# A change to a kernel

A Trainium2 kernel in Tile. Each change is traced through the code before it is run; then its result is given, and at the end why.

## The inputs

From the reference program:

~~~python
D_MODEL = 1024
BATCH = 1
SEQ = 1024
DEPTH = 1
DEC_BATCH = 8
DEC_SEQ = 1
PAST_LEN = 4096
PAGE_SIZE = 128
GLA_HEADS = 4
GLA_DK = 64
GLA_DV = 128
GLA_GATE_RANK = 16
GLA_GATE_NORM = 16.0
GLA_CHUNK = 64
MLA_HEADS = 4
MLA_NOPE = 128
MLA_ROPE = 64
MLA_V = 128
MLA_Q_RANK = 256
MLA_KV_RANK = 128
ROPE_THETA = 10000.0
Q_BLOCK = 128
MLA_SCALE = 1.0 / math.sqrt(MLA_NOPE + MLA_ROPE)
D_FF = 2816
EPS = 1e-6
GLA_WIDTH = GLA_HEADS * GLA_DV
MLA_WIDTH = MLA_HEADS * MLA_V
MIX_WIDTH = GLA_WIDTH + MLA_WIDTH
IN_SPLITS = (GLA_HEADS * GLA_DK, GLA_HEADS * GLA_DK, GLA_WIDTH, GLA_WIDTH, GLA_GATE_RANK,
             MLA_Q_RANK, MLA_KV_RANK, MLA_ROPE)
IN_WIDTH = sum(IN_SPLITS)
kernel_name = "hymba_gla_mla_macaron_step"
_first_inputs = setup_inputs
_narrow_inputs = setup_inputs
~~~

The reference program's inputs, by name, type and shape:

~~~text
x_prompt: float32 [1, 1024, 1024]
x_sample: float32 [8, 1, 1024]
cache_kv: float32 [1, 320, 128, 128]
cache_pe: float32 [1, 320, 128, 64]
state_gla: float32 [1, 8, 4, 64, 128]
page_table: int32 [8, 32]
ffn1_norm_w: float32 [1, 1024]
ffn1_w_gate: float32 [1, 1024, 2816]
ffn1_w_up: float32 [1, 1024, 2816]
ffn1_w_down: float32 [1, 2816, 1024]
mix_norm_w: float32 [1, 1024]
w_in: float32 [1, 1024, 2000]
gla_w_a_up: float32 [1, 16, 256]
gla_b_a: float32 [1, 256]
gla_norm_w: float32 [1, 128]
mla_q_norm_w: float32 [1, 256]
mla_w_uq: float32 [1, 256, 768]
mla_kv_norm_w: float32 [1, 128]
mla_w_uk: float32 [1, 128, 4, 128]
mla_w_uv: float32 [1, 128, 4, 128]
w_out: float32 [1, 1024, 1024]
ffn2_norm_w: float32 [1, 1024]
ffn2_w_gate: float32 [1, 1024, 2816]
ffn2_w_up: float32 [1, 1024, 2816]
ffn2_w_down: float32 [1, 2816, 1024]
final_norm_w: float32 [1024]
~~~

## The kernel

This version passes the check below. Parts that the changes do not touch are left out, as marked.

~~~python
import math
from contextlib import ExitStack
import numpy as np
import concourse.bass as bass
import concourse.tile as tile
from concourse import mybir
from concourse._compat import with_exitstack
F32 = mybir.dt.float32
F32R = mybir.dt.float32r
BF = mybir.dt.bfloat16
I32 = mybir.dt.int32
U8 = mybir.dt.uint8
AF = mybir.ActivationFunctionType
OP = mybir.AluOpType
AX = mybir.AxisListType
PSUM = bass.MemoryType.PSUM
DRAM = bass.MemoryType.DRAM
P = 128
D = 1024
KD = D // P
SEQ = 1024
NS = 8
T = SEQ + NS
BL = 260
# ... lines 25 to 27 left out
NP = FF // P // 2
# ... lines 29 to 31 left out
PAST = 4096
NPOOL = 320
NEG = -1.0e30
COL_Q, COL_K, COL_V, COL_G, COL_A, COL_CQ, COL_CKV, COL_KPE = 0, 256, 512, 1024, 1536, 1552, 1808, 1936
# ... lines 36 to 63 left out
def hybrid_step(ctx: ExitStack, tc: tile.TileContext, I, O, C):
    nc = tc.nc
    V, S, PE, GP = nc.vector, nc.scalar, nc.tensor, nc.gpsimd
    ld = nc.sync
    def pool(name, bufs=1, **kw):
# ... lines 69 to 74 left out
    def split(out_h, out_l, src, eng=V):
        S.activation(out_h, src, AF.Copy)
        eng.tensor_sub(out_l, src, out_h)
    def mm3(ps, pairs):
        n = 3 * len(pairs)
        i = 0
        for wh, wl, xh, xl in pairs:
            for w_, x_ in ((wh, xh), (wh, xl), (wl, xh)):
                PE.matmul(ps, w_, x_, start=i == 0, stop=i == n - 1)
                i += 1
    const = ctx.enter_context(tc.tile_pool(name="const", bufs=1))
    dram = ctx.enter_context(tc.tile_pool(name="dram", bufs=1, space=DRAM))
    ident = const.tile([P, P], F32, name="ident")
# ... lines 88 to 103 left out
    def sumsq(acc, sqp, src, m, n, eng=None):
# ... lines 105 to 111 left out
        ps = rbank()
# ... lines 113 to 120 left out
    def spread_all(R, r, sqp, L, scale=1.0):
# ... lines 122 to 128 left out
    def rstd(R, acc, sqp, s, inv_n, scale=1.0):
# ... lines 130 to 133 left out
    def spread(r, sqp, ps, n, scale=1.0):
# ... lines 135 to 139 left out
        raw = rawp.tile([P, KD, P], F32, name="raw", tag="raw")
# ... lines 141 to 145 left out
    N = [(cs.stop - cs.start) // 2 for cs in CH]
# ... lines 147 to 157 left out
                h, l = [pl.tile([P, 4, n], F32R, name=f"b{z}{i}", bufs=1) for z in "hl"]
# ... lines 159 to 178 left out
    def left_blocks(w, p, plain=False):
        raw = []
        for j in range(2):
            t = rawp.tile([P, 4, 2 * P], F32, name="raw", tag="raw")
# ... lines 183 to 195 left out
        s1, s2, s4 = [cr.tile([P, 4, P], F32, name="sl", tag="sl", bufs=3) for _ in range(3)]
# ... lines 197 to 212 left out
                p = pab.tile([P, 512], F32, name="pp", tag="pp")[:, :n]
# ... lines 214 to 234 left out
                p = pab.tile([P, 512], F32, name="pp", tag="pp")[:, :n]
# ... lines 236 to 238 left out
    def first_steps(wg, wu, B, k0, loaded, between=None):
# ... lines 240 to 250 left out
    KG = [list(range(k, min(k + 2, NP))) for k in range(0, NP, 2)]
    NT = N[0] + N[1]
# ... lines 253 to 263 left out
    def gate_up(wg, wu, B, k0, start, loaded):
        steps = [(p, (0, 1)) for p in range(k0, NP)] + [(p, (1,)) for p in range(k0)]
# ... lines 266 to 290 left out
    def down(Q, order, U, x, each, last_split):
# ... lines 292 to 295 left out
        def make(b, g):
            _, place, how = plan[b]
# ... lines 298 to 300 left out
        def load(b, g):
            i, place, _ = plan[b]
# ... lines 303 to 306 left out
            raw = rawp.tile([P, 2, NT], F32, name="traw", tag="raw")[:, :k]
# ... lines 308 to 316 left out
        steps = [(b, g) for b in range(7) for g in order]
        ahead = load(*steps[0])
        for n, (b, g) in enumerate(steps):
            i = plan[b][0]
            th, tl, ah, al = ahead
            if g == order[0]:
                c0b = [pab.tile([P, 512], F32, name="pp", tag="pp") for _ in range(2)]
                c1b = [pab.tile([P, 512], F32, name="pp", tag="pp") for _ in range(4)]
                bank = [[c0b[m // 2][:, m % 2 * 256:m % 2 * 256 + 256] for m in range(4)], [t[:, :N[1]] for t in c1b]]
# ... lines 326 to 329 left out
            for m in range(4):
                ms = slice(m * P, m * P + P)
                for kk in range(len(KG[g])):
                    first, last = g == order[0] and kk == 0, g == order[-1] and kk == len(KG[g]) - 1
# ... lines 334 to 369 left out
    rw_cm, rawp = pool("raw", 4, side="right")
# ... lines 371 to 377 left out
    tiles = [(t * P, P, I["x_prompt"][0, t * P:(t + 1) * P, :]) for t in range(8)] + [(SEQ, NS, I["x_sample"][:, 0, :])]
    xin = [xp.tile([P, D], F32, name=f"xin{i}", bufs=1) for i in range(9)]
    def fetch_x(i, t):
        n, src = tiles[i][1:]
# ... lines 382 to 403 left out
    def natural(c, q, ts):
        dgs = [token_factor(i, c) for i in ts]
        for hf in range(2):
            for i, dg in zip(ts, dgs):
# ... lines 408 to 416 left out
                for h in range(2):
                    a, e = max(o, h * N[c]), min(o + n, (h + 1) * N[c])
                    if a < e:
                        w_ = nw1[:, 4 * hf:4 * hf + 4].rearrange("p (m o) -> p m o", o=1).to_broadcast([P, 4, e - a])
# ... lines 421 to 446 left out
    def order(k0):
# ... lines 448 to 508 left out
        S.activation(hi, x, AF.Copy, scale=nwm[:, m:m + 1])
# ... lines 510 to 532 left out
        for _ in range(2 if b < 6 else 8):
# ... lines 534 to 558 left out
    for t_ in (qpp, qlp):
        GP.memset(t_, 0.0)
# ... lines 561 to 566 left out
    bb = gp.tile([P, 2, T], F32, name="bb")
    vn = gp.tile([P, 8, 512], F32, name="vn")
    psX_cm, psx = pool("psX", 1, space=PSUM)
    ps_cm, ps = pool("psA", 3, space=PSUM)
    psG_cm, psg = pool("psG", 2, space=PSUM)
    def bank(name="ps"):
        return ps.tile([P, 512], F32, name=name, tag="ps")
    rbank = bank
# ... lines 575 to 579 left out
    def win_weights(src):
        with tc.high_priority(offset=AHEAD):
            return (*wtile(src), src.shape[1])
    def win_tile(src, evict, wt=None, blocks=BLKS3):
        if wt is None:
            wt = win_weights(src)
        h, l, n = wt
        for s in blocks:
            p = mbank()[:, :s.stop - s.start]
            xh, xl = xparts(s)
            mm3(p[:n], [(h[:, k, :n], l[:, k, :n], xh[:, k], xl[:, k]) for k in range(KD)])
            with tc.high_priority(offset=AHEAD):
# ... lines 592 to 600 left out
    wt = [win_weights(w_in[:, c:c + P]) for c in (COL_CKV, COL_CQ)]
    for blocks in (BLKS[:2], BLKS[2:]):
# ... lines 603 to 605 left out
        for w_, ev in zip(wt, (ev_ckv, ev_cq(0))):
            win_tile(None, ev, w_, blocks)
    win_tile(w_in[:, COL_CQ + P:COL_CQ + 2 * P], ev_cq(1), blocks=BLKS)
    raw = rawp.tile([P, KD, P], F32, name="raw", tag="raw")
    ld.dma_start(raw[:, :, :64], w_in[:, COL_KPE:COL_KPE + 64].rearrange("(k p) f -> p k f", p=P))
    ld.dma_start(raw[:, :, 64:80], w_in[:, COL_A:COL_A + 16].rearrange("(k p) f -> p k f", p=P))
    wh = wp.tile([P, KD, P], F32R, name="wh", tag="wh")
    wl = wp.tile([P, KD, P], F32R, name="wl", tag="wl")
    with tc.high_priority(offset=AHEAD):
        split(wh[:, :, :80], wl[:, :, :80], raw[:, :, :80])
# ... lines 616 to 622 left out
    def ev_ka(p, s):
        n = s.stop - s.start
        V.tensor_mul(kraw[:, s], p[:64], R[:64, s])
        al = pr.tile([P, BL], F32, name="al", tag="al", bufs=1)
        V.tensor_mul(al[64:80, :n], p[64:80], R[64:80, s])
        for t in range(2):
            z = bank()
            PE.matmul(z[:, :n], wau[64:80, t * P:(t + 1) * P], al[64:80, :n], start=True, stop=True)
            a_ = le[:, t, s]
            V.tensor_scalar(a_, z[:, :n], ba[:, t:t + 1], None, op0=OP.add)
            V.tensor_scalar(bb[:, t, s], a_, 0.0, None, op0=OP.min)
            V.scalar_tensor_tensor(a_, bb[:, t, s], 2.0, a_, op0=OP.mult, op1=OP.subtract)
    win_tile(None, ev_ka, (wh, wl, 80), BLKS)
    S.activation(le, le, AF.Exp)
    S.activation(le, le, AF.Ln, bias=1.0)
    V.tensor_sub(bb, bb, le)
    for t in range(2):
        for c in range(8):
            cs = slice(c * P, (c + 1) * P)
            V.tensor_tensor_scan(bb[:, t, cs], ones, bb[:, t, cs], 0.0, op0=OP.mult, op1=OP.add)
    def store_tokens(src, w, s0, n, dst, keep=None):
        p = bank()
        PE.transpose(p[:n, :w], src[:w, s0:s0 + n], ident[:w, :w])
        o = keep if keep is not None else pr.tile([P, P], F32, name="o_", tag="o_")
        V.tensor_copy(o[:n, :w], p[:n, :w])
# ... lines 648 to 655 stand in the diff
        sw = pool_.tile([P, W], F32, name="sw", tag="sw", bufs=1)[:, :L]
        for r in range(0, n, 64):
            S.activation(sw[r:r + 32], src[r + 32:r + 64], AF.Copy)
            S.activation(sw[r + 32:r + 64], src[r:r + 32], AF.Copy)
        V.tensor_mul(sw[:n], sw[:n], sin)
        V.tensor_mul(dst, src, cos)
        V.tensor_add(dst, dst, sw[:n])
    lat = ckv
    kp = pr.tile([64, T], F32, name="kp", tag="kp", bufs=1)
    for s in BLKS:
        n = s.stop - s.start
        acc = pr.tile([P, BL], F32, name="acc", tag="acc")
        sumsq(acc, pr, ckv[:, s], 0, n)
        Rk = pr.tile([P, BL], F32, name="Rk", tag="Rk")
        rstd(Rk[:, :n], acc, pr, s, 1.0 / 128)
        acc = pr.tile([P, BL], F32, name="acc", tag="acc")
        for m in range(2):
            sumsq(acc, pr, cq[:, m, s], m, n)
        Rq = pr.tile([P, BL], F32, name="Rk", tag="Rk")
        rstd(Rq[:, :n], acc, pr, s, 1.0 / 256, scale=MLA_SCALE)
        V.scalar_tensor_tensor(lat[:, s], ckv[:, s], kvw[:, :1], Rk[:, :n], op0=OP.mult, op1=OP.mult)
        for m in range(2):
            V.scalar_tensor_tensor(cq[:, m, s], cq[:, m, s], qw[:, m:m + 1], Rq[:, :n], op0=OP.mult, op1=OP.mult)
    for s in BLKS:
        rope(pr, "ropew", kp[:, s], kraw[:, s], 64, s)
    latd = dram.tile([P, SEQ], F32, name="latd")
    kpd = dram.tile([64, SEQ], F32, name="kpd")
    ld.dma_start(latd, lat[:, :SEQ])
    qnd = dram.tile([P, 2, SEQ], F32, name="qnd")
    ld.dma_start(qnd, cq[:, :, :SEQ])
    ld.dma_start(kpd, kp[:, :SEQ])
    V.tensor_copy(lat_s, lat[:, SEQ:])
    V.tensor_copy(kp_s, kp[:64, SEQ:])
# ... lines 689 to 691 left out
    store_tokens(lat, P, SEQ, NS, O["new_kv_sample"][0, :, 0, :], keep=latn_s)
    store_tokens(kp, 64, SEQ, NS, O["new_pe_sample"][0, :, 0, :])
    w_uq, w_uk, w_uv = I["mla_w_uq"][0], I["mla_w_uk"][0], I["mla_w_uv"][0]
    wq = pr.tile([P, 2, 6, P], F32, name="wq", bufs=1)
    for k in range(2):
        src = w_uq[k * P:(k + 1) * P].rearrange("p (h d) -> p h d", h=4)
# ... lines 698 to 700 left out
    ld.dma_start(uk, w_uk)
    ss = slice(SEQ, T)
    qs_n = pr.tile([P, 6, NS], F32, name="qs_n", bufs=1)
    qrs = pr.tile([P, 2, NS], F32, name="qrs", bufs=1)
    p = bank().rearrange("p (h x) -> p h x", h=8)
# ... lines 706 to 709 left out
    for t in range(2):
        rope(pr, "ropew", qrs[:, t], qs_n[:, 4 + t], P, ss)
        for hh in range(2):
            a = slice(64 * hh, 64 * hh + 64)
            V.tensor_copy(qpp[:64, :, 2 * t + hh], qrs[a, t])
    for h in range(4):
        p = bank()
        PE.transpose(p[:, :P], uk[:, h], ident)
# ... lines 718 to 721 left out
    for t in range(2):
        win_tile(w_in[:, COL_Q + t * P:COL_Q + (t + 1) * P],
                 lambda p, s, t=t: V.scalar_tensor_tensor(q2[:, t, s], p, 0.125, R[:, s], op0=OP.mult, op1=OP.mult))
# ... lines 725 to 733 left out
    for t_ in qts + [qd] + sds + sts:
        GP.memset(t_, 0.0)
    J = 4
    NU = PAST // (P * J)
# ... lines 738 to 740 left out
    kb = const.tile([P, NU], I32, name="kb")
    ld.dma_start(kb, C["keybase"])
    idx = const.tile([P, NU, NS], I32, name="idx")
    for u in range(NU):
        V.tensor_scalar(idx[:, u], pt, P // J, None, op0=OP.mult)
# ... lines 746 to 752 left out
    def halves(ap, s):
        v_ = ap.rearrange("p t (n two s) -> p t n two s", two=2, s=s)
        return v_[:, :, :, 0, :], v_[:, :, :, 1, :]
    def levels(qr, st):
        hs = slice(qr * 256, qr * 256 + 256)
        B_, K_, Q_ = bb[:, :, hs], k2[:, :, hs], q2[:, :, hs]
        for li, sz in enumerate((64, 32, 16, 8, 4, 2, 1)):
# ... lines 760 to 776 left out
            for hh in range(2):
                pp = slice(64 * hh, 64 * hh + 64)
# ... lines 779 to 793 left out
        for t in range(2):
            for hh in range(2):
                pp = slice(64 * hh, 64 * hh + 64)
# ... lines 797 to 801 left out
    def gla_norm(src, n, gk, tag="on"):
        ss = gk.tile([P, 8], F32, name="gss", tag="gss")
        on = gk.tile([P, 4, P], F32, name="on", tag=tag, bufs=1)
# ... lines 805 to 818 left out
    def chunks(qr):
# ... lines 820 to 823 left out
        S.activation(qe, B_, AF.Exp, scale=1.0 / 16)
# ... lines 825 to 830 left out
        S.activation(ke, ke, AF.Exp, scale=1.0 / 16)
        (GP if qr < 2 else V).tensor_mul(ke, ke, k2[:, :, hs].rearrange("p t (c i) -> p t c i", i=P))
        for c in range(2):
            ch = qr * 2 + c
            cs = slice(c * P, (c + 1) * P)
            po = bank().rearrange("p (h v) -> p h v", h=4)
            for t in range(2):
# ... lines 838 to 847 left out
                for hh in range(2):
                    pp, vs = slice(64 * hh, 64 * hh + 64), slice(hh * P, (hh + 1) * P)
# ... lines 850 to 857 left out
    for c in range(2):
        vw = []
        for kg in range(2):
            raw = rawp.tile([P, 4, 256], F32, name="vraw", tag="raw")
# ... lines 862 to 868 left out
        for t in range(9):
# ... lines 870 to 874 left out
            for k in range(KD):
                h, l = vw[k // 4]
                for x_, w_ in ((xh, h), (xl, h), (xh, l)):
                    PE.matmul(p[:n, :256], x_[:, k], w_[:, k % 4, :], start=i == 0, stop=i == 3 * KD - 1)
                    i += 1
            cs = slice(c * 256, (c + 1) * 256)
            if t < 8:
                with tc.high_priority(offset=AHEAD):
                    S.activation(vn[:, t, cs], p[:, :256], AF.Copy, scale=rtok[:, t:t + 1])
            else:
                vs_ = gk.tile([NS, 256], F32, name="vs_", tag="on", bufs=NON)
                S.activation(vs_, p[:n, :256], AF.Copy, scale=rtok[:n, t:t + 1])
                ld.dma_start(vsd[:, cs], vs_)
    chunks(0)
    G = []
# ... lines 890 to 894 left out
    def gate(h):
        if h < 3:
            g = gk.tile([P, T], F32, name="G", tag="G", bufs=3)
            G.append({s.start: g[:, s] for s in BLKS3})
        else:
            G.append({s.start: gk.tile([P, 512], F32, name="G3", tag=t, bufs=b)[:, :s.stop - s.start]
# ... lines 901 to 908 left out
    S.activation(sm, bb[:, :, SEQ:], AF.Exp, scale=1.0 / 16)
    osn = gk.tile([P, 4, NS], F32, name="osn", bufs=1)
    for t in range(2):
        qp = gk.tile([P, NS, 2], F32, name="qp", tag="qp")
        GP.memset(qp, 0.0)
        for hh in range(2):
            pp = slice(64 * hh, 64 * hh + 64)
            V.tensor_copy(qp[pp, :, hh], q2[pp, t, SEQ:])
        po_ = bank().rearrange("p (b x) -> p b x", x=2)
        for b0 in range(0, NS, 4):
# ... lines 919 to 922 left out
            for hh in range(2):
                src = vsd[b0:b0 + 4, (2 * t + hh) * P:(2 * t + hh + 1) * P]
                ld.dma_start(vb[64 * hh:64 * hh + 64], src.rearrange("(o b) v -> o b v", o=1).to_broadcast([64, 4, P]))
            for b in range(4):
                k_ = k2[:, t, SEQ + b0 + b:SEQ + b0 + b + 1]
                V.tensor_scalar_mul(vb[:, b], vb[:, b], k_)
                V.scalar_tensor_tensor(S0[:, b], S0[:, b], sm[:, t, b0 + b:b0 + b + 1], vb[:, b], op0=OP.mult, op1=OP.add)
# ... lines 930 to 932 left out
    p = bank().rearrange("p (h v) -> p h v", h=4)
    for h in range(4):
        PE.transpose(p[:NS, h], osn[:, h], ident)
    p = gla_norm(p, NS, gk)
    S.activation(Y[:, :, SEQ:], p[:, :, :NS], AF.Copy, scale=gw[:, :1])
# ... lines 938 to 943 left out
    chunks(3)
    gate(3)
    gate_out()
    early_raw = []
    for srcs in ([qnd[:, 0]], [qnd[:, 1]], [latd], [kpd, kpd]):
        raw = rawp.tile([P, SEQ], F32, name="raw", tag="raw")
        w = P // len(srcs)
        for i, src in enumerate(srcs):
            ld.dma_start(raw[i * w:(i + 1) * w], src)
        early_raw.append(raw)
    close(wp_cm)
    close(x_cm)
    close(psW_cm)
    psD_cm, psd = pool("psD", 2, space=PSUM, side="right")
    def dbank(name="pd"):
        return psd.tile([P, 512], F32, name=name, tag="pd")
    ym_cm, ymp = pool("ymla", side="right")
    ym_h = ymp.tile([P, 4, T], F32R, name="ym_h")
# ... lines 962 to 969 stand in the diff
    qbp = ep.tile([P, NS, 2, 32], F32, name="qbp", bufs=1)
    dpT = ep.tile([P, J, 4, 32], F32, name="dpT", bufs=1)
    for t_ in (qbl, qbp, dpT):
        GP.memset(t_, 0.0)
    for dst, src, nb in ((qbl, qlp, 4), (qbp, qpp, 2)):
        for cb in range(nb):
            for a in range(4):
# ... lines 977 to 1028 stand in the diff
        for bi in range(4):
# ... lines 1030 to 1083 stand in the diff
    close(ps_cm)
    close(psX_cm)
    ps_cm, ps = pool("psA_", 2, space=PSUM)
    psB_cm, psc = pool("psB", 3, space=PSUM)
    psO_cm, pso = pool("psO", 1, space=PSUM)
    qn_cm, qnp = pool("qn")
    qn_h = qnp.tile([P, 2, SEQ], F32R, name="qn_h")
    qn_l = qnp.tile([P, 2, SEQ], F32R, name="qn_l")
    lat_h = qnp.tile([P, SEQ], F32R, name="lat_h")
    lat_l = qnp.tile([P, SEQ], F32R, name="lat_l")
    kp_h = qnp.tile([P, SEQ], F32R, name="kp_h")
    kp_l = qnp.tile([P, SEQ], F32R, name="kp_l")
    a_cm, ap_ = pool("attn", 2)
    for h_, l_, raw in zip((qn_h[:, 0], qn_h[:, 1], lat_h, kp_h), (qn_l[:, 0], qn_l[:, 1], lat_l, kp_l), early_raw):
        split(h_, l_, raw)
    causal = ap_.tile([P, P], F32, name="causal", bufs=1)
    ld.dma_start(causal, C["causal"])
    identb = ap_.tile([P, P], BF, name="identb", bufs=1)
    causalb = ap_.tile([P, P], BF, name="causalb", bufs=1)
    V.tensor_copy(identb, ident)
    V.tensor_copy(causalb, causal)
    QB = [slice(256 * m, 256 * m + 256) for m in range(4)]
    def uq_tile(srcs):
        raw = ap_.tile([P, 2, P], F32, name="uqr", tag="uqr", bufs=1)
        o = 0
        for src in srcs:
            n = src.shape[1]
            ld.dma_start(raw[:, :, o:o + n], src.rearrange("(k p) f -> p k f", p=P))
            o += n
        h = ap_.tile([P, 2, P], F32R, name="uqh", tag="uqh", bufs=1)
# ... lines 1114 to 1237 stand in the diff
    close(psO_cm)
    close(psB_cm)
    close(ps_cm)
    close(psD_cm)
    psW_cm, psw = pool("psW_", 2, space=PSUM, side="right")
    ps_cm, pab = pool("ps_", 6, space=PSUM)
    qp_cm, qp = pool("q_")
    cb_cm, cb0 = pool("blocks0_")
    xt_cm, xtp = pool("xT_")
    yg_cm, ygp = pool("yg_", side="right")
    wp_cm, wp = pool("wp_", 2, side="right")
    rbank = wbank
    yg_h = ygp.tile([P, 4, T], F32R, name="yg_h")
    yg_l = ygp.tile([P, 4, T], F32R, name="yg_l")
    x2d = [dram.tile([P, KD, 2 * N[c]], F32, name=f"x2d{c}") for c in range(2)]
    Rc = [xtp.tile([P, 520], F32, name=f"Rc{c}") for c in range(2)]
    for h in range(4):
        raw = rawp.tile([P, SEQ], F32, name="yraw", tag="raw")
        i, o = ((2, 0), (2, 256), (2, 512), (2, 768))[h]
        GP.tensor_copy(raw[:1, :1], f32(ym_h[:1, i, o:o + 1]))
        ld.dma_start(raw, ygs[:, h, :SEQ])
        split(yg_h[:, h, :SEQ], yg_l[:, h, :SEQ], raw)
    raw = rawp.tile([P, 4, NS], F32, name="yrs", tag="raw")
    ld.dma_start(raw, ygs[:, :, SEQ:])
    split(yg_h[:, :, SEQ:], yg_l[:, :, SEQ:], raw)
    def two(ap):
        return ap.rearrange("p (h t) -> p h t", h=2)
    def project(c):
        n = N[c]
        q4 = [halved(new_q()) for _ in range(2)]
        acc = xtp.tile([P, 520], F32, name="acc", tag="acc", bufs=1)
        for m in range(KD):
            with tc.high_priority(offset=AHEAD):
                wt = wtile(I["w_out"][0][:, m * P:(m + 1) * P])
            x = q4[m // 4][:, m % 4, :, :n]
            ld.dma_start(x, two(xsp[:, m, CH[c]]))
            for hs in ([slice(0, 2)] if c == 0 else [slice(0, 1), slice(1, 2)]):
                w_ = (hs.stop - hs.start) * n
                g = slice(CH[c].start + hs.start * n, CH[c].start + hs.stop * n)
                p = pbank()[:, :w_]
                mm3(p, [(wt[0][:, 4 + k], wt[1][:, 4 + k], ym_h[:, k, g], ym_l[:, k, g]) for k in range(4)]
                    + [(wt[0][:, k], wt[1][:, k], yg_h[:, k, g], yg_l[:, k, g]) for k in range(4)])
                xs = x[:, hs]
                pv = p.rearrange("p (h t) -> p h t", t=n)
                with tc.high_priority(offset=AHEAD):
# ... lines 1283 to 1286 left out
                else:
                    sq = wp.tile([P, 512], F32, name="sq", tag="sq", bufs=2)[:, :w_].rearrange("p (h t) -> p h t", t=n)
# ... lines 1289 to 1294 left out
        for m in range(KD):
            x = q4[m // 4][:, m % 4, :, :n]
            V.scalar_tensor_tensor(x, x, nw2[:, m:m + 1], two(Rc[c][:, :2 * n]), op0=OP.mult, op1=OP.mult)
# ... lines 1298 to 1311 left out
    def start2(i):
        nonlocal qa_cm, dn_cm, dn
        if i == NP:
# ... lines 1315 to 1317 left out
            quarter(Q2, qa, I["ffn2_w_down"][0], "a11", order(K2))
# ... lines 1319 to 1338 left out
    def half(c, t, hf, bank):
        n, o, _ = tokens_of(c, t)
# ... lines 1341 to 1344 left out
    def factor(a, b, r):
        V.tensor_add(r, a, b)
        V.tensor_scalar(r, r, 1.0 / D, EPS, op0=OP.mult, op1=OP.add)
        GP.tensor_tensor(r, r, mhalf[:r.shape[0], :1], op=OP.pow)
    def final(c, t):
# ... lines 1350 to 1352 left out
        pts = [half(c, t, hf, wbank) for hf in range(2)]
# ... lines 1354 to 1370 left out
    def final_first():
        pts, y0 = [], []
        def stats(i):
# ... lines 1374 to 1376 left out
            y0.append(tlp.tile([P, 512], F32, name=f"y0{i}", bufs=1))
# ... lines 1378 to 1380 left out
        for i, (c, t) in enumerate(ends):
            if i + 1 < len(ends):
                stats(i + 1)
            n, _, dst = tokens_of(c, t)
# ... lines 1385 to 1389 left out
    ready = [(0, 0), (0, 1), (1, 4), (1, 5)]
    def each2(b, g):
        if b in (4, 5):
            if left:
                c, m = left.pop(0)
                raw = rawp.tile([P, 2, 520], F32, name="xraw", tag="raw")[:, :, :2 * N[c]]
# ... lines 1396 to 1427 left out
def kernel(**inputs):
# ... lines 1429 to 1434 left out
    arrays, I, O, C = {}, {}, {}, {}
    for name in _INS:
        a = _np.ascontiguousarray(inputs[name])
        arrays[f"in_{name}_dram"] = a
        I[name] = nc.dram_tensor(f"in_{name}_dram", a.shape, _mybir.dt.from_np(a.dtype), kind="ExternalInput").ap()
# ... lines 1440 to 1443 left out
    for i, (name, shape) in enumerate(_OUTS):
# ... lines 1445 to 1449 left out
~~~

## The check

Each version is built for the chip and then run in the instruction-level simulator with its race detector on. The run must end, and the outputs must be finite and agree with the reference within bounds. A version can fail by a data race, a semaphore race, a deadlock, NaN or inf, wrong values, a read of memory that it has not written, or a refusal by the build. The simulator fills memory that was never written with NaN and refuses most reads of bytes that still belong to an earlier tile. Tile gives a tile its slot at its first write; tiles of one tag take their slots in the order in which the code first writes them, while other ready work may be reordered; a deadlock over slots is found when the kernel is built. The race detector takes semaphore waits and drains, with what follows from them, as order. Queue order serves between TensorE's matmuls and transposes, except in the row-tile case below; on another engine it does not order a compute instruction's write after an earlier compute instruction's read, whatever the distance. It also counts as data races, when nothing orders them, two engines on one PSUM bank and 32-partition quadrant, reads included; two matmuls from different row tiles of one tiling mode into one bank and quadrant; and two Pool instructions in which different Q7 cores both read or both write the same 16 partitions, the cores being counted from each operand's start partition. A wait on an engine's compute instruction covers its earlier compute instructions. Most reads of SBUF or PSUM bytes last written under another tensor's name are refused, padding included.

## Change 1, to the kernel above

~~~diff
--- before.py
+++ after.py
@@ -648,8 +648,8 @@
         ld.dma_start(dst, o[:n, :w])
     def rope(pool_, tag, dst, src, n, s):
         L = s.stop - s.start
-        W = 512 if tag == "pp" else BL
-        w = pool_.tile([P, 2 * W], F32, name="ropew", tag=tag, bufs=3 if tag == "pp" else 1)
+        W = 512 if tag == "raw" else BL
+        w = rawp.tile([P, 2 * W], F32, name="ropew", tag="raw") if tag == "raw" else pool_.tile([P, 2 * W], F32, name="ropew", tag=tag, bufs=1)
         cos, sin = w[:n, :L], w[:n, W:W + L]
         ld.dma_start(cos, C["cos"][:n, s])
         ld.dma_start(sin, C["sin"][:n, s])
@@ -962,8 +962,6 @@
     ym_l = ymp.tile([P, 4, T], F32R, name="ym_l")
     e_cm, ep = pool("dec", 2, side="right")
     oT = ep.tile([P, NS, 4], F32, name="oT", bufs=1)
-    uv = ep.tile([P, 4, P], F32, name="uv", bufs=1)
-    ld.dma_start(uv, w_uv)
     dsel = ep.tile([P, 272], F32, name="dsel", bufs=1)
     ld.dma_start(dsel, C["dsel"])
     qbl = ep.tile([P, NS, 4, 32], F32, name="qbl", bufs=1)
@@ -977,52 +975,62 @@
                 S.activation(dst[32 * a:32 * a + 32, :, cb, 4 * a:4 * a + 4], src[32 * cb:32 * cb + 32, :, :4], AF.Copy)
     grp = {}
     ready = {}
-    def prepare(g, u):
-        kvs, kts, pts = [], [], []
+    def fetch(g, u):
+        got = []
         for b2 in range(2):
-            kvt = ep.tile([P, 2, J, P], F32, name="kvt", tag="kvt", bufs=3)
-            pet = ep.tile([P, 2, J, 64], F32, name="pet", tag="pet", bufs=3)
+            kvt = ep.tile([P, 2, J, P], F32, name="kvt", tag="kvt", bufs=4)
+            pet = ep.tile([P, 2, J, 64], F32, name="pet", tag="pet", bufs=2)
             for bi in range(2):
                 b = 4 * g + 2 * b2 + bi
                 off = bass.IndirectOffsetOnAxis(ap=idx[:, u, b:b + 1], axis=0)
                 for t_, rows in ((kvt[:, bi], kv_rows), (pet[:, bi], pe_rows)):
                     GP.indirect_dma_start(out=t_.rearrange("p j c -> p (j c)"), out_offset=None, in_=rows, in_offset=off)
-            kT = ep.tile([P, 2, J, P], F32, name="kT", tag="kT", bufs=2)
-            V.transpose(kT.rearrange("p b j c -> p (b j c)"), kvt.rearrange("p b j c -> p (b j c)"))
-            peT = ep.tile([P, 2, J, 64], F32, name="peT", tag="peT", bufs=2)
-            V.transpose(peT.rearrange("p b j c -> p (b j c)"), pet.rearrange("p b j c -> p (b j c)"))
-            for bi in range(2):
-                kvs.append(kvt[:, bi])
-                kts.append(kT[:, bi])
-                pts.append(peT[:, bi])
-        ready[g, u] = kvs, kts, pts
+            got.append((kvt, pet))
+        ready[g, u] = got, []
+    def turn(g, u, i):
+        got, out = ready[g, u]
+        src = got[i // 2][i % 2]
+        t_ = ep.tile(list(src.shape), F32, name=("kT", "peT")[i % 2], tag=("kT", "peT")[i % 2], bufs=2)
+        V.transpose(t_.rearrange("p b j c -> p (b j c)"), src.rearrange("p b j c -> p (b j c)"))
+        out.append(t_)
     def softmax(g, u, sc, n, pout):
         stat = grp[g][0]
         V.tensor_reduce(stat[:, 0, u:u + 1], sc[:, :n], AX.X, OP.max, negate=True)
         S.activation(pout[:, :n], sc[:, :n], AF.Exp, bias=stat[:, 0, u:u + 1], accum_out=stat[:, 1, u:u + 1])
     rows = [slice(32 * bi, 32 * bi + 32) for bi in range(4)]
-    def dec_unit(g, u):
+    live = {}
+    def dec_scores(g, u):
         if u == 0:
-            grp[g] = (ep.tile([P, 3, NU + 1], F32, name="stat", tag="stat"), ep.tile([P, NU + 1, P], F32, name="oc", tag="oc", bufs=1))
-        oc = grp[g][1]
-        kvs, kts, pts = ready.pop((g, u))
+            grp[g] = [ep.tile([P, 3, NU + 1], F32, name="stat", tag="stat"), None]
+        got, out = ready.pop((g, u))
         d = dbank("dsc")
-        sc, pTp, po = d[:, :P], d[:, P:384], d[:, 384:]
-        steps = [(qbl, kts, cb) for cb in range(4)] + [(qbp, pts, cb) for cb in range(2)]
-        for n, (q_, k_, cb) in enumerate(steps):
+        sc = d[:, :P]
+        live[g, u] = d, [got[bi // 2][0][:, bi % 2] for bi in range(4)]
+        steps = [(qbl, 0, cb) for cb in range(4)] + [(qbp, 1, cb) for cb in range(2)]
+        for n, (q_, i, cb) in enumerate(steps):
             for bi in range(4):
-                PE.matmul(sc[rows[bi]].rearrange("p (j k) -> p j k", j=J), q_[:, 4 * g + bi, cb], k_[bi][:, :, 32 * cb:32 * cb + 32],
-                          start=n == 0, stop=n == 5)
+                PE.matmul(sc[rows[bi]].rearrange("p (j k) -> p j k", j=J), q_[:, 4 * g + bi, cb],
+                          out[2 * (bi // 2) + i][:, bi % 2, :, 32 * cb:32 * cb + 32], start=n == 0, stop=n == 5)
+    def dec_softmax(g, u):
         pp = ep.tile([P, P], F32, name="dpp", tag="dpp")
-        softmax(g, u, sc, P, pp)
+        softmax(g, u, live[g, u][0][:, :P], P, pp)
+        live[g, u] += (pp,)
+    def dec_turn(g, u):
+        d, _, pp = live[g, u]
+        pTp = d[:, P:384]
         for j in range(J):
             for a in range(4):
                 PE.matmul(pTp[rows[a], 64 * j:64 * j + 64], pp[:, 32 * j:32 * j + 32], dsel[:, 64 * a:64 * a + 64], start=True, stop=True)
         S.activation(dpT.rearrange("p j t r -> p (j t) r")[:, :, :16], pTp.rearrange("p (x r) -> p x r", r=16), AF.Copy)
+    def dec_values(g, u):
+        d, kvs, _ = live.pop((g, u))
+        po = d[:, 384:]
+        if u == 0:
+            grp[g][1] = ep.tile([P, NU + 1, P], F32, name="oc", tag="oc", bufs=1)
         for j in range(J):
             for bi in range(4):
                 PE.matmul(po[rows[bi]], dpT[:, j, bi], kvs[bi][:, j], start=j == 0, stop=j == J - 1)
-        S.activation(oc[:, u], po, AF.Copy)
+        S.activation(grp[g][1][:, u], po, AF.Copy)
     def dec_combine(g):
         stat, oc = grp[g]
         p = dbank()
@@ -1030,54 +1038,57 @@
             b = 4 * g + bi
             PE.matmul(p[rows[bi], :NS], qlp[:, b], lat_s, start=True, stop=False)
             PE.matmul(p[rows[bi], :NS], qpp[:64, b], kp_s, start=False, stop=True)
+        yield
         sn = ep.tile([P, NS], F32, name="sn", tag="sn")
         V.tensor_add(sn, p[:, :NS], newmask[:, g * NS:(g + 1) * NS])
         pn = ep.tile([P, NS], F32, name="pn", tag="pn")
         softmax(g, NU, sn, NS, pn)
+        yield
         p = dbank()
         PE.transpose(p[:NS, :P], pn, ident)
         pnT = ep.tile([NS, P], F32, name="pnT", tag="pnT", bufs=1)
         V.tensor_copy(pnT, p[:NS, :P])
+        yield
         p = dbank()
         PE.matmul(p[:, :P], pnT, latn_s, start=True, stop=True)
         V.tensor_copy(oc[:, NU], p[:, :P])
+        yield
         cx = [ep.tile([P, 32], F32, name=f"cx{i}", tag=f"cx{i}", bufs=1) for i in range(4)]
         for t_ in cx[::2]:
             V.memset(t_, 0.0)
         V.tensor_reduce(cx[0][:, 0:1], stat[:, 0, :], AX.X, OP.min)
         V.transpose(cx[1], cx[0])
+        yield
         V.tensor_reduce(cx[2][:, 16:20], cx[1][:, :16].rearrange("p (a h) -> p h a", h=4), AX.X, OP.min)
         V.tensor_copy(cx[2][:, :16].rearrange("p (a h) -> p a h", h=4),
                       cx[2][:, 16:20].rearrange("p (o h) -> p o h", o=1).to_broadcast([P, 4, 4]))
         V.transpose(cx[3], cx[2])
+        yield
         S.activation(stat[:, 2, :], stat[:, 0, :], AF.Exp, bias=cx[3][:, 0:1], scale=-1.0)
+        yield
         V.tensor_mul(stat[:, 1, :], stat[:, 1, :], stat[:, 2, :])
         V.tensor_reduce(cx[2][:, 20:21], stat[:, 1, :], AX.X, OP.add)
+        yield
         om = ep.tile([P, P], F32, name="om", tag="om", bufs=1)
         V.tensor_scalar_mul(om, oc[:, 0], stat[:, 2, 0:1])
         for u in range(1, NU + 1):
             V.scalar_tensor_tensor(om, oc[:, u], stat[:, 2, u:u + 1], om, op0=OP.mult, op1=OP.add)
+            if u % 3 == 0:
+                yield
         lr = ep.tile([P, P], F32, name="lr", tag="lr", bufs=1)
         V.tensor_scalar_mul(lr, ones, cx[2][:, 20:21])
+        yield
         p = dbank()
         PE.matmul(p[:, :16], om, dsel[:, 256:], start=True, stop=True)
         PE.matmul(p[:, 16:32], lr, dsel[:, 256:], start=True, stop=True)
+        yield
         V.reciprocal(cx[0][:, :16], p[:, 16:32])
         V.tensor_mul(oT[:, 4 * g:4 * g + 4].rearrange("p b r -> p (b r)"), p[:, :16], cx[0][:, :16])
     for h in range(4):
         t, hh = h // 2, h % 2
         ld.dma_start(O["new_gla_prompt"][0, 0, h], sds[t][64 * hh:64 * hh + 64, hh * P:(hh + 1) * P])
     units = [(g, u) for g in range(2) for u in range(NU)]
-    def decode(n):
-        for _ in range(min(n, len(units))):
-            g, u = units.pop(0)
-            dec_unit(g, u)
-            if units:
-                prepare(*units[0])
-            if u == NU - 1:
-                dec_combine(g)
-    prepare(*units[0])
-    decode(2)
+    fetch(*units[0])
     close(gw_cm)
     close(g_cm)
     close(psG_cm)
@@ -1114,124 +1125,249 @@
         l = ap_.tile([P, 2, P], F32R, name="uql", tag="uql", bufs=1)
         split(h, l, raw)
         return h, l
-    pend = None
-    for t in range(2):
-        hs2 = slice(2 * t, 2 * t + 2)
-        wt = uq_tile([w_uq[:, (2 * t + hh) * 192 + P:(2 * t + hh) * 192 + 192] for hh in range(2)])
-        qs = [ap_.tile([P, SEQ], F32R, name=f"qs{hh}", tag=f"qs{hh}", bufs=1) for hh in range(2)]
-        for s in (slice(0, 512), slice(512, SEQ)):
-            p = bank()
-            mm3(p, [(wt[0][:, k], wt[1][:, k], qn_h[:, k, s], qn_l[:, k, s]) for k in range(2)])
-            qpr = ap_.tile([P, 512], F32, name="qpr", tag="qpr", bufs=1)
-            rope(ap_, "pp", qpr, p, P, s)
-            for hh in range(2):
-                a, c = slice(64 * hh, 64 * hh + 64), slice(64 - 64 * hh, 128 - 64 * hh)
-                S.activation(qs[hh][a, s], qpr[a], AF.Copy)
-                V.tensor_sub(qs[hh][c, s], qpr[a], qs[hh][a, s])
-        if pend:
-            outputs(*pend)
-            pend = None
-        v_h = ap_.tile([P, 8, 256], F32R, name="v_h", tag="v_h", bufs=1)
-        v_l = ap_.tile([P, 8, 256], F32R, name="v_l", tag="v_l", bufs=1)
-        uv_h = ap_.tile([P, 256], F32R, name="uv_h", tag="uv_h", bufs=1)
-        uv_l = ap_.tile([P, 256], F32R, name="uv_l", tag="uv_l", bufs=1)
-        split(uv_h, uv_l, uv[:, hs2].rearrange("p h d -> p (h d)"))
-        for j in range(8):
-            js = slice(j * P, (j + 1) * P)
-            p = bank()[:, :256]
-            PE.matmul(p, lat_h[:, js], uv_h, start=True, stop=False)
-            PE.matmul(p, lat_l[:, js], uv_h, start=False, stop=False)
-            PE.matmul(p, lat_h[:, js], uv_l, start=False, stop=True)
-            split(v_h[:, j], v_l[:, j], p)
+    traced = tc.nc.cur_bb.bb.instructions
+    first = len(traced)
+    W, QS, Vv, K, UK, UV, Qm = {}, {}, {}, {}, {}, {}, {}
+    slack = []
+    def tick():
+        if slack and next(slack[0], slack) is slack:
+            slack.pop(0)
+    def load_uk(h):
+        ukr = ap_.tile([P, P], F32, name="ukr", tag="ukr", bufs=1)
+        ld.dma_start(ukr, w_uk[:, h])
+        UK[h] = [ap_.tile([P, P], F32R, name=f"uk_{z}", tag=f"uk_{z}", bufs=1) for z in "hl"]
+        split(*UK[h], ukr)
+    def load_uv(t):
+        uvr = rawp.tile([P, 2, P], F32, name="uvr", tag="raw")
+        ld.dma_start(uvr, w_uv[:, 2 * t:2 * t + 2])
+        UV[t] = [ap_.tile([P, 256], F32R, name=f"uv_{z}", tag=f"uv_{z}", bufs=1) for z in "hl"]
+        split(*UV[t], uvr.rearrange("p h d -> p (h d)"))
+        Vv[t] = [ap_.tile([P, 8, 256], F32R, name=f"v_{z}", tag=f"v_{z}", bufs=1) for z in "hl"]
+    def load_uq(h):
+        W[h] = uq_tile([w_uq[:, h * 192:h * 192 + P]])
+    def load_uqr(t):
+        W["r", t] = uq_tile([w_uq[:, (2 * t + hh) * 192 + P:(2 * t + hh) * 192 + 192] for hh in range(2)])
+        QS[t] = [ap_.tile([P, SEQ], F32R, name=f"qs{hh}", tag=f"qs{hh}", bufs=1) for hh in range(2)]
+    def rotary(t, b):
+        s, wt, qs = slice(512 * b, 512 * b + 512), W["r", t], QS[t]
+        p = bank()
+        mm3(p, [(wt[0][:, k], wt[1][:, k], qn_h[:, k, s], qn_l[:, k, s]) for k in range(2)])
+        qpr = ap_.tile([P, 512], F32, name="qpr", tag="qpr", bufs=1)
+        rope(ap_, "raw", qpr, p, P, s)
         for hh in range(2):
-            h = 2 * t + hh
-            wt = uq_tile([w_uq[:, h * 192:h * 192 + P]])
-            uk_h = ap_.tile([P, P], F32R, name="uk_h", tag="uk_h", bufs=1)
-            uk_l = ap_.tile([P, P], F32R, name="uk_l", tag="uk_l", bufs=1)
-            ukr = ap_.tile([P, P], F32, name="ukr", tag="ukr", bufs=1)
-            ld.dma_start(ukr, w_uk[:, h])
-            split(uk_h, uk_l, ukr)
-            k_h = ap_.tile([P, SEQ], F32R, name="k_h", tag="k_h", bufs=1)
-            k_l = ap_.tile([P, SEQ], F32R, name="k_l", tag="k_l", bufs=1)
-            for b in range(2):
-                s = slice(b * 512, b * 512 + 512)
-                p = bank()
-                mm3(p, [(uk_h, uk_l, lat_h[:, s], lat_l[:, s])])
-                split(k_h[:, s], k_l[:, s], p)
-            def scores(m):
-                s = QB[m]
-                p = bank()[:, :256]
-                mm3(p, [(wt[0][:, k], wt[1][:, k], qn_h[:, k, s], qn_l[:, k, s]) for k in range(2)])
-                q_h = ap_.tile([P, 256], F32R, name="q_h", tag="q_h")
-                q_l = ap_.tile([P, 256], F32R, name="q_l", tag="q_l")
-                split(q_h, q_l, p)
-                prs = []
-                for qi in range(2):
-                    i = 2 * m + qi
-                    ql, qg = slice(qi * P, (qi + 1) * P), slice(i * P, (i + 1) * P)
-                    keys = (i + 1) * P
-                    mx = ap_.tile([P, 8], F32, name="mx", tag="mx", bufs=4)
-                    pp = ap_.tile([P, SEQ], F32, name="pp", tag="pp", bufs=3)
-                    parts = []
-                    for c, k0 in enumerate(range(0, keys, 512)):
-                        n = min(512, max(256, keys - k0))
-                        ks = slice(k0, k0 + n)
-                        diag = k0 <= i * P < k0 + 512
-                        sc = psc.tile([P, 512], F32, name="sc", tag="sc")
-                        PE.matmul(sc[:, :n], q_h[:, ql], k_h[:, ks], start=True, stop=False)
-                        PE.matmul(sc[:, :n], q_h[:, ql], k_l[:, ks], start=False, stop=False)
-                        PE.matmul(sc[:, :n], q_l[:, ql], k_h[:, ks], start=False, stop=False)
-                        PE.matmul(sc[:, :n], qs[hh][:, qg], kp_h[:, ks], start=False, stop=False)
-                        PE.matmul(sc[:, :n], qs[hh][:, qg], kp_l[:, ks], start=False, stop=not diag)
-                        if diag:
-                            PE.matmul(sc[:, i * P - k0:i * P - k0 + P], identb, causalb, start=False, stop=True)
-                        n = min(512, keys - k0)
-                        V.tensor_reduce(mx[:, c:c + 1], sc[:, :n], AX.X, OP.max, negate=True)
-                        parts.append((sc, k0, n))
-                    bias = mx[:, 0:1]
-                    if len(parts) == 2:
-                        V.tensor_tensor(mx[:, 2:3], mx[:, 0:1], mx[:, 1:2], op=OP.min)
-                        bias = mx[:, 2:3]
-                    for c, (sc, k0, n) in enumerate(parts):
-                        S.activation(pp[:, k0:k0 + n], sc[:, :n], AF.Exp, bias=bias, accum_out=mx[:, 3 + c:4 + c])
-                    tot = mx[:, 3:4]
-                    if len(parts) == 2:
-                        V.tensor_add(mx[:, 5:6], mx[:, 3:4], mx[:, 4:5])
-                        tot = mx[:, 5:6]
-                    V.reciprocal(mx[:, 6:7], tot)
-                    V.tensor_scalar_mul(pp[:, :keys], pp[:, :keys], mx[:, 6:7])
-                    if qi == 0:
-                        V.memset(pp[:, keys:keys + P], 0.0)
-                    prs.append(pp)
-                return prs
-            def outputs(m, prs, h, hh, v_h, v_l):
-                nk = 2 * m + 2
-                pts = []
-                for j in range(0, nk, 2):
-                    pT_h = ap_.tile([P, 2, 256], F32R, name="pT_h", tag="pT_h", bufs=3)
-                    pT_l = ap_.tile([P, 2, 256], F32R, name="pT_l", tag="pT_l", bufs=3)
-                    p = bank().rearrange("p (j q) -> p j q", j=2)
-                    for jj in range(2):
-                        for qi in range(2):
-                            PE.transpose(p[:, jj, qi * P:(qi + 1) * P], prs[qi][:, (j + jj) * P:(j + jj + 1) * P], ident)
-                    with tc.high_priority(offset=100):
-                        split(pT_h, pT_l, p)
-                    pts += [(pT_h[:, 0], pT_l[:, 0]), (pT_h[:, 1], pT_l[:, 1])]
-                p = pso.tile([P, 512], F32, name="po", tag="po")[:, :256]
-                vs = slice(hh * P, (hh + 1) * P)
-                mm3(p, [(v_h[:, j, vs], v_l[:, j, vs], *pts[j]) for j in range(nk)])
-                split(ym_h[:, h, m * 256:(m + 1) * 256], ym_l[:, h, m * 256:(m + 1) * 256], p)
-            for m in range(4):
-                prs = scores(m)
-                if pend:
-                    outputs(*pend)
-                pend = (m, prs, h, hh, v_h, v_l)
-                decode(1)
-    outputs(*pend)
+            a, c = slice(64 * hh, 64 * hh + 64), slice(64 - 64 * hh, 128 - 64 * hh)
+            S.activation(qs[hh][a, s], qpr[a], AF.Copy)
+            V.tensor_sub(qs[hh][c, s], qpr[a], qs[hh][a, s])
+    def values(t, j):
+        js, (uv_h, uv_l) = slice(j * P, (j + 1) * P), UV[t]
+        p = bank()[:, :256]
+        for i, (l_, r_) in enumerate(((lat_h, uv_h), (lat_l, uv_h), (lat_h, uv_l))):
+            PE.matmul(p, l_[:, js], r_, start=i == 0, stop=i == 2)
+        split(Vv[t][0][:, j], Vv[t][1][:, j], p)
+    def keys(h, b):
+        if b == 0:
+            K[h] = [ap_.tile([P, SEQ], F32R, name=f"k_{z}", tag=f"k_{z}", bufs=1) for z in "hl"]
+        s = slice(b * 512, b * 512 + 512)
+        p = bank()
+        mm3(p, [(*UK[h], lat_h[:, s], lat_l[:, s])])
+        split(K[h][0][:, s], K[h][1][:, s], p)
+    def queries(h, m):
+        p = bank()[:, :256]
+        wt, s = W[h], QB[m]
+        mm3(p, [(wt[0][:, k], wt[1][:, k], qn_h[:, k, s], qn_l[:, k, s]) for k in range(2)])
+        Qm[h, m] = [ap_.tile([P, 256], F32R, name=f"q_{z}", tag=f"q_{z}") for z in "hl"]
+        split(*Qm[h, m], p)
+    def scores(h, m, qi):
+        (q_h, q_l), (k_h, k_l), qs = Qm[h, m], K[h], QS[h // 2][h % 2]
+        i = 2 * m + qi
+        ql, qg, keys_ = slice(qi * P, (qi + 1) * P), slice(i * P, (i + 1) * P), (i + 1) * P
+        parts = []
+        for k0 in range(0, keys_, 512):
+            n = min(512, max(256, keys_ - k0))
+            ks = slice(k0, k0 + n)
+            diag = k0 <= i * P < k0 + 512
+            sc = psc.tile([P, 512], F32, name="sc", tag="sc")
+            PE.matmul(sc[:, :n], q_h[:, ql], k_h[:, ks], start=True, stop=False)
+            PE.matmul(sc[:, :n], q_h[:, ql], k_l[:, ks], start=False, stop=False)
+            PE.matmul(sc[:, :n], q_l[:, ql], k_h[:, ks], start=False, stop=False)
+            PE.matmul(sc[:, :n], qs[:, qg], kp_h[:, ks], start=False, stop=False)
+            PE.matmul(sc[:, :n], qs[:, qg], kp_l[:, ks], start=False, stop=not diag)
+            if diag:
+                PE.matmul(sc[:, i * P - k0:i * P - k0 + P], identb, causalb, start=False, stop=True)
+            parts.append((sc, min(512, keys_ - k0)))
+        return parts, ap_.tile([P, 8], F32, name="mx", tag="mx", bufs=4)
+    def maximum(parts, mx):
+        for c, (sc, n) in enumerate(parts):
+            V.tensor_reduce(mx[:, c:c + 1], sc[:, :n], AX.X, OP.max, negate=True)
+        if len(parts) == 2:
+            V.tensor_tensor(mx[:, 2:3], mx[:, 0:1], mx[:, 1:2], op=OP.min)
+    def exps(parts, mx, qi):
+        pps = []
+        for c, (sc, n) in enumerate(parts):
+            pp = ap_.tile([P, 512], F32, name="pp", tag="pp", bufs=6)
+            bias = mx[:, 2:3] if len(parts) == 2 else mx[:, 0:1]
+            S.activation(pp[:, :n], sc[:, :n], AF.Exp, bias=bias, accum_out=mx[:, 3 + c:4 + c])
+            pps.append((pp, n))
+        if qi == 0:
+            V.memset(pp[:, n:n + P], 0.0)
+        return pps
+    def factor(parts, mx):
+        tot = mx[:, 3:4]
+        if len(parts) == 2:
+            V.tensor_add(mx[:, 5:6], mx[:, 3:4], mx[:, 4:5])
+            tot = mx[:, 5:6]
+        V.reciprocal(mx[:, 6:7], tot)
+    def scale(pps, mx):
+        for pp, n in pps:
+            S.activation(pp[:, :n], pp[:, :n], AF.Copy, scale=mx[:, 6:7])
+    class Values:
+        def __init__(self, h, m, prs):
+            self.h, self.m, self.prs, self.n = h, m, prs, m + 1
+            self.ps, self.pts, self.po = {}, {}, None
+        def turn(self, j):
+            if j < self.n:
+                p = self.ps[j] = bank().rearrange("p (j q) -> p j q", j=2)
+                for jj in range(2):
+                    for qi in range(2):
+                        k = (2 * j + jj) * P
+                        PE.transpose(p[:, jj, qi * P:(qi + 1) * P], self.prs[qi][k // 512][0][:, k % 512:k % 512 + P], ident)
+        def part(self, j):
+            if j < self.n:
+                t = self.pts[j] = [ap_.tile([P, 2, 256], F32R, name=f"pT_{z}", tag=f"pT_{z}", bufs=3) for z in "hl"]
+                split(*t, self.ps[j])
+        def product(self, j):
+            if j >= self.n:
+                return
+            if j == 0:
+                self.po = pso.tile([P, 512], F32, name="po", tag="po")[:, :256]
+            vs = slice((self.h % 2) * P, (self.h % 2 + 1) * P)
+            v_h, v_l = Vv[self.h // 2]
+            pt_h, pt_l = self.pts[j]
+            for jj in range(2):
+                k = 2 * j + jj
+                for i, (w_, x_) in enumerate(((v_h, pt_h), (v_h, pt_l), (v_l, pt_h))):
+                    PE.matmul(self.po, w_[:, k, vs], x_[:, jj], start=k + i == 0, stop=k == 2 * self.n - 1 and i == 2)
+        def out(self):
+            s = slice(self.m * 256, (self.m + 1) * 256)
+            split(ym_h[:, self.h, s], ym_l[:, self.h, s], self.po)
+    load_uqr(0)
+    rotary(0, 0)
+    load_uk(0)
+    keys(0, 0)
+    load_uv(0)
+    values(0, 0)
+    values(0, 1)
+    rotary(0, 1)
+    load_uq(0)
+    queries(0, 0)
+    for i in range(4):
+        turn(*units[0], i)
+    steps = [(h, m) for h in range(4) for m in range(4)]
+    old = None
+    for i, (h, m) in enumerate(steps):
+        g, u = units[i]
+        after = units[i + 1] if i + 1 < len(units) else None
+        new = steps[i + 1] if i + 1 < len(steps) else None
+        if after:
+            fetch(*after)
+        s0 = scores(h, m, 0)
+        dec_scores(g, u)
+        maximum(*s0)
+        if m == 3 and h < 3:
+            load_uk(h + 1)
+            if h == 1:
+                load_uqr(1)
+                load_uv(1)
+            else:
+                load_uq(h + 1)
+        pr0 = exps(*s0, 0)
+        dec_softmax(g, u)
+        tick()
+        if after:
+            turn(*after, 0)
+        s1 = scores(h, m, 1)
+        maximum(*s1)
+        factor(*s0)
+        if old:
+            old.turn(0)
+            old.turn(1)
+            old.part(0)
+            old.part(1)
+        tick()
+        dec_turn(g, u)
+        pr1 = exps(*s1, 1)
+        if after:
+            turn(*after, 1)
+        tick()
+        if m == 3 and h == 1:
+            rotary(1, 0)
+        if old:
+            old.product(0)
+            old.turn(2)
+            old.part(2)
+        scale(pr0, s0[1])
+        factor(*s1)
+        tick()
+        if i and h % 2 == 0:
+            values(h // 2, 2 * m)
+        if after:
+            turn(*after, 2)
+        if old:
+            old.product(1)
+            old.turn(3)
+            old.part(3)
+        dec_values(g, u)
+        tick()
+        scale(pr1, s1[1])
+        if i and h % 2 == 0:
+            values(h // 2, 2 * m + 1)
+        if m == 1:
+            keys(h, 1)
+        if m == 3 and h < 3:
+            keys(h + 1, 0)
+            if h == 1:
+                rotary(1, 1)
+                load_uq(2)
+        if after:
+            turn(*after, 3)
+        if old:
+            old.product(2)
+        tick()
+        if new:
+            queries(*new)
+        if old:
+            old.product(3)
+            old.out()
+        old = Values(h, m, (pr0, pr1))
+        if u == NU - 1:
+            slack.append(dec_combine(g))
+    old.turn(0)
+    old.turn(1)
+    old.part(0)
+    old.part(1)
+    tick()
+    for j in range(4):
+        old.product(j)
+        old.turn(j + 2)
+        tick()
+        old.part(j + 2)
+        tick()
+    old.out()
+    while slack:
+        tick()
+    uv = rawp.tile([P, 4, P], F32, name="uvr", tag="raw")
+    ld.dma_start(uv, w_uv)
     for h in range(4):
         p = dbank()
         PE.matmul(p[:, :NS], uv[:, h], oT[:, :, h], start=True, stop=True)
         split(ym_h[:, h, SEQ:], ym_l[:, h, SEQ:], p[:, :NS])
+    last = {}
+    for ins in list(traced[first:]):
+        if ins.engine in (mybir.EngineType.PE, mybir.EngineType.Activation, mybir.EngineType.DVE):
+            if ins.engine in last:
+                tc.add_manual_dep(ins, last[ins.engine].name, mybir.DependencyInfo(
+                    mybir.DependencyClass.NoSync, mybir.DependencyReason.DATA), reason="in the order of the text")
+            last[ins.engine] = ins
     close(a_cm)
     close(qn_cm)
     close(e_cm)
~~~

### Trace

1. Hunks in order.
 - `rope`: the cos/sin tile for tag "raw" moves to `rawp` (4 slots); other callers keep one slot.
 - Decode setup: the early `uv` load goes; it is reloaded at the end under tag "raw".
 - `prepare` splits into `fetch` (gathers; `kvt` 4 slots, `pet` 2) and `turn` (DVE transposes; `kT`/`peT` 2). `dec_unit` splits into `dec_scores`, `dec_softmax`, `dec_turn`, `dec_values`; `oc` (1 slot) is now made in `dec_values` at `u == 0`.
 - `dec_combine` becomes a generator, advanced by `tick()`.
 - Attention becomes one 16-step loop. `pp` becomes [P,512] with 6 slots; `q_`, `k_`, `v_`, `uv_`, `pT_` tags are made in new places; `Values` spreads the old step's output product over the next step.
 - At the end, `tc.add_manual_dep(ins, last[ins.engine].name, ...)` chains every PE, ACT and DVE instruction traced since `first`, "in the order of the text".

2. Gather slots. `fetch(*after)` at step i makes two `kvt` while unit i holds two: 4 of 4. The two new `pet` need the previous pair, whose readers are `turn(…,1)` and `turn(…,3)` one step earlier. `kT` for the next unit is first written by `turn(*after, 0)`, after `dec_scores(g, u)` has issued the matmuls reading the old one. Each wait points backwards in the text.

3. Weight slots. `uqh/uql` have one slot. At (0,3), `load_uq(1)` follows `queries(0,3)`, which ran at the end of (0,2). At (1,3), `load_uqr(1)` takes the slot, both `rotary(1,·)` read it, then `load_uq(2)` takes it before `queries(2,0)`. `QS[1]` is first written by `rotary(1,0)`, behind `scores(1,3,1)`, the last reader of `QS[0]`. `K[h+1]` is first written by `keys(h+1,0)`, behind `scores(h,3,1)`. Block 1 of the keys is written at m = 1 and first needed at m = 2, where i = 4 gives k0 = 512. These hold.

4. PSUM slots: `psD` 2 + `psA_` 2 + `psB` 3 + `psO` 1 = 8 banks. A decode unit holds one `pd`, and a combine holds at most one between ticks: 2 of 2. For `sc`, s1's two parts need three slots beside s0's, and `exps(*s0, 0)` precedes s1. `turn(0)` and `turn(1)` take both `ps` slots and `part(0)`, `part(1)` free them before `turn(2)`.

5. `pp`, 6 slots, at (h,3). The old step (h,2) holds 4, `exps(*s0)` takes 2, and `exps(*s1)` needs 2 more. `turn(0)` and `turn(1)` have already read both first chunks (keys 0..511), so two slots are freed before it; only the second chunks wait for `turn(2)`. With a free pool of slots this suffices. At (h+1,0): 4 old + 1 + 1 = 6.

6. `v_h`/`v_l`, `bufs=1`. `load_uv(1)` at (1,3) only names `Vv[1]`; its slot is taken at the first write. `if i and h % 2 == 0: values(h // 2, 2 * m)` at step i = 8, (2,0), calls `values(1,0)`, whose `split(Vv[t][0][:, j], …)` begins with an ACT write of the new `v_h`. Is the old `v_h` dead there? At that step `old` is `Values(1,3)`, n = 4, and its `product` reads `Vv[self.h // 2]` = `Vv[0]`.

7. Text of step 8 from there: `values(1,0)`, then `old.product(1)`, `old.turn(3)`, `old.part(3)`, later `old.product(2)`, `old.product(3)`. So the old `v_h` still has three products ahead. The ACT write in `values(1,0)` waits for release of `Vv[0]`, hence for `product(3)` on PE. `product(3)` reads `pts[3]`, whose high half `part(3)` writes by ACT, later in the text. The chain makes that ACT instruction come after the waiting one. The cycle is: ACT split of `values(1,0)` → `product(3)` → ACT split of `part(3)` → ACT split of `values(1,0)`. No slot is left to break it.

8. Does the chain cover these? `first = len(traced)` is taken before the prologue, and the loop covers `traced[first:]` for the three engines, so both ACT instructions are inside. The later instruction is passed with the earlier one's name; the stated reason is text order. The edge carries no semaphore but still fixes the order on the engine. Without the chain, `part(3)` might have been moved ahead; with it that freedom is gone.

9. `oc`, one slot. NU = 4096/512 = 8, so unit (1,0) is step 8. `slack.append(dec_combine(0))` runs at the end of step 7. In step 8 four ticks precede `dec_values(1,0)`: after the softmax, after the parts, after `turn(*after, 1)`, after `factor(*s1)`. Those four segments run through `V.tensor_copy(oc[:, NU], …)`. The reads of the old `oc` begin at segment 9, `V.tensor_scalar_mul(om, oc[:, 0], stat[:, 2, 0:1])`, in step 9.

10. `dec_values(1,0)` makes the new `oc` and writes it by `S.activation(grp[g][1][:, u], po, AF.Copy)`. That ACT write waits for the old `oc`, hence for the DVE reads of segment 9. Those need `stat[:, 2, :]`, written by the ACT Exp of segment 7, later than the copy in the text. ACT order closes a second cycle, independent of the first. It comes after `values(1,0)` in step 8.

11. Remaining places. `rope` on tag "raw" needs a `rawp` slot after the `early_raw` splits, which precede it. The final `uv` load precedes its matmuls under its own name. `qi == 0` zeroes `pp[:, n:n + P]`; n is at most 384 in its chunk, so column 511 is the last. `dpT` columns outside `[:16]` keep the earlier memset. The space total cannot be formed from the printed lines. No earlier refusal is visible.

12. Weighing: two cycles over single-slot tags (`v_h`, then `oc`) exist on every schedule that honours the manual edges. No data ordering fault was found, and a slot deadlock is detected during the build, before any simulation. The forecast is a deadlock met first at `values(1,0)` in step (2,0).

Verdict before the run: it deadlocks (chance of passing: 5 in 100).

### Result

The version deadlocked.

~~~text
DeadlockException: Deadlock detected!
Tile pet_14160 (needed by I-14166, InstDMACopy from kernel.py::987) is waiting for a slot of tag 'pet' (without tag= or offset=, a tile's tag is its name) of pool 'dec' (bufs=2); all of that tag's slots are held by pet_13915, pet_14146.
Tile v_h_13700 (needed by I-14063, InstActivation from kernel.py::76) is waiting for a slot of tag 'v_h' (without tag= or offset=, a tile's tag is its name) of pool 'attn' (bufs=1); all of that tag's slots are held by v_h_12240.
Tile ps_14109 (needed by I-14110, InstMatmult from kernel.py::1165) is waiting for a slot of tag 'ps' (without tag= or offset=, a tile's tag is its name) of pool 'psA_' (bufs=2); all of that tag's slots are held by ps_14059, ps_14073.
Tile kvt_14335 (needed by I-14339, InstDMACopy from kernel.py::987) is waiting for a slot of tag 'kvt' (without tag= or offset=, a tile's tag is its name) of pool 'dec' (bufs=4); all of that tag's slots are held by kvt_13900, kvt_13914, kvt_14145, kvt_14159.
If the tiles on a line above must be live at the same time, raise bufs= for their tag or give some of them another tag.
  line 1582, in kernel: with _tile.TileContext(nc) as tc:
~~~

## Trying a fix

Steps 6 and 7 found it: v_h_13700, wanted by I-14063 in `split`, waits for v_h_12240. A repair needs `values` behind `old.product(3)`; a second buffer costs 16 KiB. Steps 9 and 10 give the same slip at `oc`, mended by finishing the old combine first.

~~~diff
--- before.py
+++ after.py
@@ -1027,4 +1027,6 @@
         po = d[:, 384:]
         if u == 0:
+            while slack:
+                tick()
             grp[g][1] = ep.tile([P, NU + 1, P], F32, name="oc", tag="oc", bufs=1)
         for j in range(J):
@@ -1309,6 +1311,4 @@
         factor(*s1)
         tick()
-        if i and h % 2 == 0:
-            values(h // 2, 2 * m)
         if after:
             turn(*after, 2)
@@ -1320,6 +1320,4 @@
         tick()
         scale(pr1, s1[1])
-        if i and h % 2 == 0:
-            values(h // 2, 2 * m + 1)
         if m == 1:
             keys(h, 1)
@@ -1339,4 +1337,7 @@
             old.product(3)
             old.out()
+        if i and h % 2 == 0:
+            values(h // 2, 2 * m)
+            values(h // 2, 2 * m + 1)
         old = Values(h, m, (pr0, pr1))
         if u == NU - 1:
~~~

Both `values` calls now follow the last product on the old `v_h`, and still precede the next step, whose products first need them. The old `oc` is read out before the new one is written; the draining combine and the unit's `d` need two `pd` slots, which exist. No space is added. The risk left is a fault after step 8 that the deadlock hid, such as a race or a slot wait in the second half. Chance of passing: 77 in 100.

The patched version passed the check.

The run confirms that the patched text builds and passes every part of the check; it was not run on a chip. The patch cures the `v_h` cycle. The try's "A repair needs `values` behind `old.product(3)`" is too strict: that place is enough, but the cycle is already gone when nothing that `old.product(3)` waits for, a `ps` slot included, is held behind the new `v_h` write; that was not run. The `oc` drain was never tested alone. Given up are the placing of both `values` calls between the old products, for head 0 too, where no older `v_h` exists, and the spreading of segments 5 to 13 of the first combine.

## Why change 1 failed

The rule is in the code and message: a slot is released only after the last use of its old tile, so when a tag has no free slot the new tile's first write waits for that tile's readers. With each engine fixed to text order, neither those readers nor anything they wait for may stand behind that write, on its own engine or through the slots and results that it holds back. A reader later in the text on another engine is harmless if nothing it waits for is so held back. In the kernel before the change, `outputs(*pend)` stood before the new `v_h`, and no chain existed.

On a chip. The build stops while the instructions are being ordered, so no program exists and nothing reaches a chip.

The trace in hindsight. The forecast was right. Steps 6 to 8 decided it and hold. The message adds the exhausted `ps` tag, a second closing path that the trace did not follow.

Step 4 is false in "s1's two parts need three slots beside s0's": two beside two would be four, but `exps(*s0, 0)` comes first, so two of the three are needed at once.

The `oc` cycle of steps 9 and 10 recounts correctly: four ticks before `dec_values(1, 0)`, reads from segment 9. The build stopped earlier, so that cycle never showed by itself. The patched version lacks it: `while slack` inside `dec_values` drains the combine at `u == 0`.

To carry over. When a change pins each engine to text order and spreads a consumer over the next loop step, find the first write of every new tile whose tag has no free slot. Follow the old tile's readers back through all they wait for, the earlier instructions of each pinned engine and the slots they need included, and check that none of it waits for that write. Placing all of it earlier in the text is the simple way to be sure.
